# A change to a kernel

A Trainium2 kernel in Tile. Each change is traced through the code before it is run; then its result is given, and at the end why.

## The inputs

From the reference program:

~~~python
D_MODEL = 1024
BATCH = 1
SEQ = 2048
DEPTH = 1
DEC_BATCH = 8
DEC_SEQ = 16
PAST_LEN = 1024
CHUNK = 64
A_HEADS = 8
A_HEAD_DIM = 64
A_WIDTH = A_HEADS * A_HEAD_DIM
A_BAND_CHUNKS = 8
A_WINDOW = A_BAND_CHUNKS * CHUNK
A_BAND = A_WINDOW + CHUNK
MAX_REL = 256
B_HEADS = 4
B_HEAD_DIM = 64
B_WIDTH = B_HEADS * B_HEAD_DIM
CONV_W = 4
C_WIDTH = D_MODEL - A_WIDTH - B_WIDTH
C_GROUP = 16
C_GROUPS = C_WIDTH // C_GROUP
C_STATE = 64
D_FF = 4 * D_MODEL
IN_SIZES = (A_WIDTH, A_WIDTH, A_WIDTH, 3 * B_WIDTH, B_HEADS, B_HEADS, B_WIDTH, C_WIDTH)
IN_WIDTH = 3 * A_WIDTH + 4 * B_WIDTH + 2 * B_HEADS + C_WIDTH
DN_ALPHA = (2.0 * DEPTH) ** 0.25
DN_BETA = (8.0 * DEPTH) ** -0.25
LN_EPS = 1e-5
RMS_EPS = 1e-6
NEG_INF = -1e30
kernel_name = 'hymba_streaming_encoder_step'
_first_inputs = setup_inputs
_narrow_inputs = setup_inputs
~~~

The reference program's inputs, by name, type and shape:

~~~text
x_prompt: float32 [1, 2048, 1024]
x_sample: float32 [8, 16, 1024]
cache_a_k: float32 [1, 8, 512, 8, 64]
cache_a_v: float32 [1, 8, 512, 8, 64]
state_b_conv: float32 [1, 8, 3, 768]
state_b_ssm: float32 [1, 8, 4, 64, 64]
state_c_re: float32 [1, 8, 16, 64]
state_c_im: float32 [1, 8, 16, 64]
w_in: float32 [1, 1024, 2824]
a_rel_bias: float32 [1, 8, 513]
b_conv_w: float32 [1, 4, 768]
b_conv_b: float32 [1, 768]
b_a_log: float32 [1, 4]
b_dt_bias: float32 [1, 4]
b_norm_w: float32 [1, 64]
c_a_re: float32 [1, 16, 64]
c_a_im: float32 [1, 16, 64]
c_log_dt: float32 [1, 16]
c_b_re: float32 [1, 16, 64, 16]
c_b_im: float32 [1, 16, 64, 16]
c_c_re: float32 [1, 16, 16, 64]
c_c_im: float32 [1, 16, 16, 64]
c_d: float32 [1, 16, 16]
c_glu_w: float32 [1, 256, 256]
c_glu_b: float32 [1, 256]
w_out: float32 [1, 1024, 1024]
ln1_g: float32 [1, 1024]
ln1_b: float32 [1, 1024]
w_up: float32 [1, 1024, 4096]
b_up: float32 [1, 4096]
w_down: float32 [1, 4096, 1024]
ln2_g: float32 [1, 1024]
ln2_b: float32 [1, 1024]
~~~

## The kernel

This version passes the check below. Parts that the changes do not touch are left out, as marked.

~~~python
import math
from contextlib import ExitStack
import numpy as np
import concourse.bass as bass
import concourse.tile as tile
from concourse import mybir
F32 = mybir.dt.float32
F32R = mybir.dt.float32r
BF16 = mybir.dt.bfloat16
I32 = mybir.dt.int32
AF = mybir.ActivationFunctionType
OP = mybir.AluOpType
AX = mybir.AxisListType
PSUM = bass.MemoryType.PSUM
DM = 1024
SEQ = 2048
NT = 2176
NTILE = 17
ALPHA = 2.0 ** 0.25
# ... lines 20 to 33 stand in the diff
        self.nc, self.tc, self.A = nc, tc, A
        self.es = ExitStack()
    def pool(self, name, bufs, space=None, es=None, side=None):
        kw = {"space": space} if space is not None else {}
        if side:
            kw["side"] = side
        if space != bass.MemoryType.DRAM:
            kw["reuse_waits"] = "tile"
        return (es or self.es).enter_context(self.tc.tile_pool(name=name, bufs=bufs, **kw))
    def split(self, hi, lo, src):
        nc = self.nc
        nc.scalar.copy(hi, src)
        nc.vector.tensor_tensor(lo, src, hi.bitcast(F32), OP.subtract)
    def mm3(self, out, lh, ll, rh, rl, first, last):
        mm = self.nc.tensor.matmul
        mm(out, lh, rh, start=first, stop=False)
        mm(out, lh, rl, start=False, stop=False)
        mm(out, ll, rh, start=False, stop=last)
# ... lines 52 to 55 left out
    def run(self, upto=99):
        nc, A = self.nc, self.A
        with self.es:
# ... lines 59 to 61 left out
            def parts(name, rows):
                return [d.tile([rows, T], F32, name=f"{name}{j}") for j, (_, T, _) in enumerate(PARTS)]
            self.bT = parts("bT", 768)
            TA = (512, 512, 512, 640)
            self.qT, self.kT = ([d.tile([512, T], F32, name=f"{n}{j}") for j, T in enumerate(TA)]
                                for n in ("qT", "kT"))
            self.gT = parts("gT", 256)
            self.vS = [d.tile([T, 512], F32, name=f"vS{j}") for j, T in enumerate(TA)]
# ... lines 70 to 77 left out
            self.mixT = d.tile([1024, NT], F32, name="mixT")
            self.x1 = d.tile([NT, DM], F32, name="x1")
# ... lines 80 to 85 left out
            if upto < 4:
                self.wes.close()
            if upto >= 4:
                with ExitStack() as fes:
                    self.w_out(fes)
# ... lines 91 to 96 left out
    def merge(self, *streams):
        now = [[0.0, i, g, p] for i, (g, p) in enumerate(streams)]
        while now:
            s = min(now)
            try:
                s[0] += next(s[2]) * s[3]
            except StopIteration:
                now.remove(s)
    def mix(self, upto):
        nc, A = self.nc, self.A
        bes, ses = ExitStack(), ExitStack()
        self.bp = self.pool("bp", 3, PSUM, es=bes, side="right")
        self.brp = self.pool("brp", 1, PSUM, es=bes, side="right")
        self.pp = self.pool("pp", 2, PSUM, es=ses)
        self.s5p = self.pool("s5p", 2, PSUM, es=ses)
        self.flip = 0
        self.parts_done = 0
        deltanet = self.deltanet()
        self.s5c = self.pool("s5c", 1, es=ses)
        with ExitStack() as es:
            dense = self.project1(es)
            next(dense)
            self.s5_setup()
            for _ in range(5):
                next(dense)
# ... lines 122 to 137 stand in the diff
        bes.close()
    def deltanet(self):
        gates = -1
        def ready(t):
            return self.parts_done > min(t // 6, 2)
        for t in [0, 2, 4, 6, 8, 10, 16, 12, 14]:
            n = 1 if t == 16 else 2
            while not ready(t + n - 1):
                yield 0.1
# ... lines 147 to 151 left out
            for i in range(n):
                st.append(self.b_pre(t + i, blk, i))
                yield 1
            TU = self.b_inverse(st, blk)
            for x, (T, U) in zip(st, TU()):
# ... lines 157 to 163 left out
                yield 1
# ... lines 165 to 167 left out
    def p_pools(self, es, n):
        self.xp = self.pool(f"xp{n}", 1, es=es)
        self.xr_p = self.pool(f"xr{n}", 6 if n == 1 else 2, es=es)
        self.w_p = self.pool(f"wp{n}", 3, es=es)
        self.st_p = self.pool(f"st{n}", 2, es=es)
    def weights(self, src, n=256):
        out = []
        for a in range(2):
            wr = self.w_p.tile([128, 4, n], F32, name="wr", tag="wr", bufs=2)
            self.nc.sync.dma_start(wr, src[:, a * 4:a * 4 + 4])
            for b in range(0, 4, 2):
                wh = self.w_p.tile([128, 2, n], F32R, name="wh", tag="wh", bufs=5)
                wl = self.w_p.tile([128, 2, n], F32R, name="wl", tag="wl", bufs=5)
# ... lines 181 to 183 left out
    def load_x(self, t0, groups):
        x = {}
        for z, (n0, n) in enumerate(groups):
            for k in range(8):
                h = self.xp.tile([128, n], F32R, name=f"xh{k}{z}", tag=f"xh{k}{z}")
                l = self.xp.tile([128, n], F32R, name=f"xl{k}{z}", tag=f"xl{k}{z}")
                xr = self.xr_p.tile([128, n], F32, name="xr", tag="xr")
                self.nc.sync.dma_start(xr, self.A["xT"][k * 128:(k + 1) * 128, t0 + n0:t0 + n0 + n])
                self.split(h, l, xr)
                x[k, z] = (h, l)
        return x
    def feat(self, idx, x, groups, out, by_group=False, w=None):
        w = w or self.weights(self.A["w_inA"][idx])
        todo = [(m, z) for m in range(2) for z in range(len(groups))]
        if by_group:
            todo.sort(key=lambda mz: mz[1])
        for m, z in todo:
            n = groups[z][1]
            ms = slice(m * 128, (m + 1) * 128)
            ps = self.pp.tile([128, 512], F32, name="pps", tag="pp")
            for k in range(8):
                self.mm3(ps[:, :n], w[k][0][:, ms], w[k][1][:, ms], *x[k, z], k == 0, k == 7)
            out(m, z, ps[:, :n])
    def to_rows(self, dst, r0, c0, groups, scale=None):
        def out(m, z, ps):
            n0, n = groups[z]
            st = self.st_p.tile([128, n], F32, name="st", tag="st")
            self.evac(st, ps, scale)
            self.nc.sync.dma_start(dst[r0 + m * 128:r0 + (m + 1) * 128, c0 + n0:c0 + n0 + n], st)
        return out
    def tok(self, src, nw, x, groups, out):
        w = self.weights(src, nw)
        for t in range(sum(n for _, n in groups) // 128):
            z, o = divmod(t, groups[0][1] // 128)
            ts = slice(o * 128, o * 128 + 128)
            ps = self.pp.tile([128, 512], F32, name="pps", tag="pp")
            for k in range(8):
                h, l = x[k, z]
                self.mm3(ps[:, :nw], h[:, ts], l[:, ts], *w[k], k == 0, k == 7)
            st = self.st_p.tile([128, nw], F32, name="st", tag="st")
            self.evac(st, ps[:, :nw])
            out(t, st)
    def project1(self, es):
        nc, A = self.nc, self.A
# ... lines 228 to 230 left out
        for j, (t0, T, groups) in enumerate(PARTS):
            w = self.weights(A["w_inA"][0])
            x = self.load_x(t0, groups)
            def keep_u(m, z, ps):
                n0, n = groups[z]
                c0 = (t0 + n0) // 16
# ... lines 237 to 239 left out
            def keep_v(t, st):
                v, rows = self.at_a(self.vS, t0 // 128 + t)
                nc.sync.dma_start(v[rows, 0:256], st[:, :256])
                nc.sync.dma_start(self.baS[j][t * 128:t * 128 + 128], st[:, 256:264])
            self.feat(0, x, groups, keep_u, by_group=True, w=w)
            yield 2
            self.tok(A["w_inG"], 264, x, groups, keep_v)
            yield 2
            for i in range(3):
                self.feat(1 + i, x, groups, self.to_rows(self.bT[j], i * 256, 0, groups))
# ... lines 250 to 274 stand in the diff
    def at_a(self, parts, t):
        j = min(t // 4, 3)
        return parts[j], slice((t - 4 * j) * 128, (t - 4 * j) * 128 + 128)
    def rsqrt(self, pool, x, n, tag):
        V = self.nc.vector
# ... lines 280 to 288 left out
        for _ in range(3):
# ... lines 290 to 300 left out
    def b_consts(self, es):
        nc, A = self.nc, self.A
        V = nc.vector
        c = self.bc = self.pool("bc", 1, es=es, side="right")
# ... lines 305 to 320 left out
        with ExitStack() as tes:
            tp = self.pool("bct", 1, es=tes, side="right")
# ... lines 323 to 332 left out
        self.egt16 = c.tile([128, 4, 8], F32, name="egt16")
# ... lines 334 to 338 left out
    def b_gates(self, j):
        nc = self.nc
        V, mm = nc.vector, nc.tensor.matmul
        t0, T, _ = PARTS[j]
        t0, n = t0 // 128, T // 128
# ... lines 344 to 365 left out
        ps = self.bp.tile([128, 512], F32, name="bps", tag="b", bufs=2)
# ... lines 367 to 388 left out
        ps = self.bp.tile([128, 512], F32, name="bps", tag="b", bufs=2)
# ... lines 390 to 397 left out
    def t2(self, name, tag="pa"):
        return self.bw.tile([128, 4, 128], F32, name=name, tag=tag, bufs=5 if tag == "pa" else 1)
    def b_pre(self, t0, blk, bi):
        nc, A = self.nc, self.A
        V, mm = nc.vector, nc.tensor.matmul
# ... lines 403 to 405 left out
        T = n * 128
# ... lines 407 to 447 left out
        for i in range(n):
            t = t0 + i
            ts = slice(i * 128, (i + 1) * 128)
# ... lines 451 to 474 left out
        st = []
        for i in range(n):
# ... lines 477 to 508 left out
            pv = ps.rearrange("p (f t) -> p f t", f=4)
# ... lines 510 to 513 left out
            for q in range(2):
                r = slice(q * 64, q * 64 + 64)
                ps = bp.tile([128, 512], F32, name="bps", tag="b", bufs=2)
                pv = ps[:, 0:256].rearrange("p (k h i) -> p k h i", k=2, h=2)
# ... lines 518 to 531 left out
    def b_inverse(self, st, blk):
        nc = self.nc
        V = nc.vector
        bw = self.bw
        P = len(st) * 32
        Ti = bw.tile([P, 2, 16, 16], F32, name="Ti", tag="Ti", bufs=1)
        tp = bw.tile([P, 256], F32, name="tp", tag="tp")
# ... lines 539 to 547 left out
        def load():
            for i, s in enumerate(st):
                k = s["t"] % NDIAG
                TU = bw.tile([128, 2, 4, 128], F32, name="TU", tag="TU", bufs=3)
                for u in range(2):
                    nc.sync.dma_start(self.diag_ap(self.tD[u, k]), Ti[i * 32:(i + 1) * 32, u])
                    nc.sync.dma_start(TU[:, u], self.heads_ap(self.tD[u, k]))
                yield TU[:, 0], TU[:, 1]
        return load
    def b_solve(self, s, T, U):
        nc = self.nc
        V, mm = nc.vector, nc.tensor.matmul
# ... lines 560 to 581 left out
        ps = bp.tile([128, 512], F32, name="bqs", tag="q", bufs=1)
        for p in range(2):
            nc.tensor.transpose(ps[:, p * 128:(p + 1) * 128],
                                ws[:, 2 * p:2 * p + 2].rearrange("p a d -> p (a d)"), self.ident)
        nc.scalar.copy(wT, ps[:, 0:256].rearrange("p (a t) -> p a t", a=2))
        s["X"], s["wT"] = R, wT
    def b_rec(self, st, o):
        nc = self.nc
        V, mm = nc.vector, nc.tensor.matmul
        S = self.S
        for i, s in enumerate(st):
            t, X, wT, qdT, qkT, kd = (s[k] for k in ("t", "X", "wT", "qdT", "qkT", "kd"))
            vn = self.bw.tile([128, 4, 64], F32, name="vn", tag="vn", bufs=2)
            for c in range(2):
                r = slice(c * 64, c * 64 + 64)
# ... lines 597 to 599 left out
                V.tensor_tensor(vn[r], X[r, :, 0:64], ps[r, 0:256].rearrange("p (h e) -> p h e", h=4), OP.subtract)
# ... lines 601 to 609 left out
                for h in range(4):
                    q = slice((h % 2) * 64, (h % 2) * 64 + 64)
# ... lines 612 to 615 left out
    def b_rec_sample(self, s, o):
        nc, A = self.nc, self.A
        V, mm = nc.vector, nc.tensor.matmul
        p_ = self.bw
# ... lines 620 to 628 stand in the diff
            r = slice(c * 64, c * 64 + 64)
            V.tensor_copy(qkf[r, :, r], qkT[r])
        def through(ps, src, last):
            for p in range(2):
                Sb, xm = t4k("Sb"), t4k("xm")
                nc.gpsimd.memset(Sb, 0.0)
# ... lines 635 to 641 stand in the diff
                    mm(ps[:, p * 128:(p + 1) * 128], xm[:, b], Sb[:, b], start=b == 0, stop=last and b == 7)
                if not last:
                    for h in (2 * p, 2 * p + 1):
                        mm(ps[:, h * 64:(h + 1) * 64], qkf[:, h], vn[:, h], start=False, stop=h % 2 == 1)
        ps = self.brp.tile([128, 512], F32, name="brs", tag="r")
        through(ps, wT, True)
        vn = p_.tile([128, 4, 64], F32, name="vns", tag="vn", bufs=2)
        V.tensor_tensor(vn, X[:, :, 0:64], ps[:, 0:256].rearrange("p (h e) -> p h e", h=4), OP.subtract)
        ps = self.brp.tile([128, 512], F32, name="brs", tag="r")
        through(ps, qdT, False)
        nc.scalar.copy(o[:, 0], ps[:, 0:256].rearrange("p (h e) -> p h e", h=4))
        for p in range(2):
            ps = self.brp.tile([128, 512], F32, name="brs", tag="r")
            for q in range(2):
                h = 2 * p + q
                r = slice(q * 64, q * 64 + 64)
                vm = self.t2("vm").rearrange("p a b -> p (a b)").rearrange("p (b e) -> p b e", b=8)
# ... lines 659 to 667 stand in the diff
        bw, bp = self.bw, self.bp
        T = n * 128
# ... lines 670 to 676 left out
        V.tensor_tensor(sq, of, rn.unsqueeze(2).to_broadcast([128, n * 4, 64]), OP.mult)
        g = bw.tile([128, 2, T], F32, name="gt", tag="po", bufs=4)
        gsrc, gs = self.at(self.gT, t0)
        gs = slice(gs.start, gs.start + T)
# ... lines 681 to 684 left out
        ps = self.brp.tile([128, 512], F32, name="brs", tag="r")
        for f in range(2):
            for i in range(n):
                nc.tensor.transpose(ps[:, f * T + i * 128:f * T + (i + 1) * 128],
                                    sq[:, i * 4 + 2 * f:i * 4 + 2 * f + 2].rearrange("p a e -> p (a e)"), self.ident)
        V.scalar_tensor_tensor(th, ps[:, 0:2 * T].rearrange("p (f t) -> p f t", f=2), self.nw, g, OP.mult, OP.mult)
        nc.sync.dma_start(self.mixT[512:768, t0 * 128:t0 * 128 + T].rearrange("(f p) t -> p f t", p=128), th)
    def s5_setup(self):
        nc = self.nc
        V = nc.vector
        c = self.s5c
        tes = ExitStack()
        tp = self.pool("s5t", 1, es=tes, side="right")
        are, aim, ldt = self.ld(tp, "s5_are"), self.ld(tp, "s5_aim"), self.ld(tp, "s5_ldt")
        x1b, x2b = self.ld(tp, "s5_x1b"), self.ld(tp, "s5_x2b")
# ... lines 700 to 702 left out
        def t16(name):
            return tp.tile([128, 16], F32, name="s5t_" + name)
# ... lines 705 to 709 left out
        kk, r, s, co, ab = t16("kk"), t16("r"), t16("s"), t16("co"), t16("ab")
# ... lines 711 to 735 left out
        den, l1, n1, n2, cr, ci = t16("den"), t16("l1"), t16("n1"), t16("n2"), t16("cr"), t16("ci")
# ... lines 737 to 763 left out
        def cmul(dr, di, ar, ai, br, bi, n):
            if n > 1:
                br, bi = br.to_broadcast([128, n, 16]), bi.to_broadcast([128, n, 16])
# ... lines 767 to 785 left out
        t2 = tp.tile([128, 16, 64], F32, name="s5tw")
# ... lines 787 to 813 left out
        hs, h1 = self.ld(tp, "s5_h0s"), tp.tile([128, 16, 8], F32, name="s5h1")
# ... lines 815 to 821 left out
    def s5(self):
        nc, A = self.nc, self.A
        V, mm = nc.vector, nc.tensor.matmul
        psum = self.s5_psum
        G = 2
# ... lines 827 to 832 left out
        for gb in range(16 // G):
# ... lines 834 to 876 left out
            pv = ps[:, :G * NC5].rearrange("p (a c) -> p a c", a=G)
# ... lines 878 to 917 left out
        dp = self.pool("s5gd", 2, es=ges, side="right")
# ... lines 919 to 924 left out
        for b in range(8):
            ts = slice(b * 2, b * 2 + 2)
            z = []
            for m in range(2):
                y = dp.tile([128, 2, NC5], F32, name="yq", tag=f"yq{m}")
# ... lines 930 to 932 left out
                w = dp.tile([128, 2, NC5], F32, name="gw", tag="gw")
# ... lines 934 to 939 left out
            for m in range(2):
                ps = psum()
# ... lines 942 to 944 left out
                w = dp.tile([128, 2, NC5], F32, name="gs", tag="gs")
                nc.scalar.activation(w, ps[:, :2 * NC5].rearrange("p (t c) -> p t c", t=2), AF.Tanh,
                                     bias=glb[:, m:m + 1])
                V.scalar_tensor_tensor(oc[m][:, :, ts].rearrange("p c t -> p t c"), w, 1.0, z[m], OP.add, OP.mult)
            yield 0.4
        for m in range(2):
            nc.sync.dma_start(self.mixT[768 + m * 128:768 + (m + 1) * 128, :],
                              oc[m].rearrange("p c t -> p (c t)"))
        ges.close()
    def attention(self, es):
        nc, A = self.nc, self.A
        c = self.pool("ac", 1, es=es, side="right")
        self.ak = self.pool("ak", 2, es=es, side="right")
        self.asp = self.pool("asp", 4, PSUM, es=es, side="right")
        self.sc = self.pool("sc", 1, es=es)
        self.sw = self.pool("sw", 1, es=es)
# ... lines 961 to 970 stand in the diff
        nc.gpsimd.memset(nb[64:128, :, 0:64], 1e30)
        self.kst, self.vt = {}, {}
        self.sample_setup(es)
        todo = []
        for i in range(16):
# ... lines 976 to 981 left out
                self.w_part(i - 2)
            if 1 <= i <= 8:
# ... lines 984 to 991 stand in the diff
    def a_kblock(self, b):
# ... lines 993 to 999 stand in the diff
                r, o = slice(q * 64, q * 64 + 64), slice(64 - q * 64, 128 - q * 64)
                hi = ks[r, q::2, ts]
                nc.scalar.copy(hi, kr[r])
                nc.vector.tensor_tensor(ks[o, q::2, ts], kr[r], hi.bitcast(F32), OP.subtract)
        self.kst[b] = ks
    def a_tile(self, i):
        nc = self.nc
        V = nc.vector
        aw = self.aw
        b, r = divmod(i, 4)
        if r == 0:
            self.a_kblock(b)
        v = aw.tile([128, 512], F32, name="vt", tag="vt", bufs=6)
# ... lines 1013 to 1019 stand in the diff
        for q in range(2):
            rr, o = slice(q * 64, q * 64 + 64), slice(64 - q * 64, 128 - q * 64)
            nc.scalar.copy(qd[rr, q::2], qr[rr])
            nc.scalar.copy(qd[o, q::2], qr[rr])
            V.tensor_tensor(ql[rr], qr[rr], qd[rr, q::2].bitcast(F32), OP.subtract)
        j0 = max(0, i - 4)
        return dict(i=i, qd=qd, ql=ql, vt=[self.vt[j] for j in range(j0, i + 1)], kst=dict(self.kst), ob=None)
    def a_scores(self, t, p):
        nc = self.nc
        V, mm = nc.vector, nc.tensor.matmul
        aw = self.aw
        i, qd, ql, kst = t["i"], t["qd"], t["ql"], t["kst"]
# ... lines 1032 to 1035 left out
        P = aw.tile([128, 2, 640], F32, name="P", tag="P", bufs=3)
        st = aw.tile([128, 4], F32, name="st", tag="ast", bufs=4)
        for q in range(2):
            h = 2 * p + q
            rr = slice(q * 64, q * 64 + 64)
            x = P[:, q, 0:128 * nk]
            nb = self.nb[:, h, 640 - 128 * nk:640]
# ... lines 1043 to 1047 left out
            for ks, c0, c1, d0, x0, n in segs:
                ps = self.asp.tile([128, 512], F32, name="aps", tag="s")
                mm(ps[:, c0:c1], qd[:, h], ks[:, h, c0:c1], start=True, stop=False)
                mm(ps[:, c0:c1], ql[rr, p], ks[rr, h, c0:c1], start=False, stop=True)
                V.tensor_tensor_reduce(x[:, x0:x0 + n], ps[:, d0:d0 + n], nb[:, x0:x0 + n], 1.0, low,
# ... lines 1053 to 1061 left out
    def a_values(self, t, p, P):
        nc = self.nc
        V, mm = nc.vector, nc.tensor.matmul
        aw = self.aw
        i, vt = t["i"], t["vt"]
        nk = len(vt)
        if t["ob"] is None:
            t["ob"] = self.aop.tile([128, 4, 128], F32, name="aob", tag="o")
        ob = t["ob"]
        PT = aw.tile([128, 10, 128], F32, name="PT", tag="PT")
        units = [(q, j) for j in range(nk) for q in range(2)]
        for u in range(0, len(units), 4):
            m = units[u:u + 4]
            ps = self.atp.tile([128, 512], F32, name="tps", tag="t")
            for k, (q, j) in enumerate(m):
                nc.tensor.transpose(ps[:, k * 128:(k + 1) * 128], P[:, q, j * 128:(j + 1) * 128], self.ident)
            src = ps[:, 0:len(m) * 128].rearrange("p (k t) -> p k t", t=128)
            if (u // 4) % 2 == 0:
                nc.scalar.copy(PT[:, u:u + len(m)], src)
            else:
                V.tensor_copy(PT[:, u:u + len(m)], src)
        for k, (q, j) in enumerate(units):
            h = 2 * p + q
            mm(ob[q * 64:q * 64 + 64, p], vt[j][:, h * 64:(h + 1) * 64], PT[:, k], start=j == 0, stop=j == nk - 1)
        if p == 3:
            os_ = aw.tile([128, 4, 128], F32, name="aos", tag="aos", bufs=1)
            nc.scalar.copy(os_, ob)
            nc.sync.dma_start(self.mixT[0:512, i * 128:(i + 1) * 128].rearrange("(f p) t -> p f t", p=128), os_)
    def sample_setup(self, es):
        nc, A = self.nc, self.A
        c = self.sc
        nb = self.snb = c.tile([128, 528], F32, name="nbs")
        rv = self.aw.tile([128, 528], F32, name="rvs", tag="PT")
        r = A["relrev"]
        for h in range(8):
            nc.sync.dma_start(rv[h * 16:(h + 1) * 16], bass.AP(
                tensor=r.tensor, offset=r.offset + h * 767 + 112, ap=[[1, 16], [1, 528]]))
# ... lines 1099 to 1105 stand in the diff
    def a_sample(self, b):
        nc, A = self.nc, self.A
        V, mm = nc.vector, nc.tensor.matmul
        w = self.sw
        o0 = 512 + b * 16
        bs = slice(b * 16, b * 16 + 16)
        K = w.tile([128, 4, 528], F32, name="sK", tag="sK")
        nc.sync.dma_start(K[:, :, 0:512], A["ckT"][b])
        nc.sync.dma_start(K[:, :, 512:528], self.kT[3][:, o0:o0 + 16].rearrange("(f p) t -> p f t", p=128))
        vt = w.tile([128, 4, 512], F32, name="sV", tag="sV")
# ... lines 1116 to 1122 stand in the diff
        P = w.tile([128, 528], F32, name="sP", tag="sP")
        st = w.tile([128, 4], F32, name="sst", tag="sst")
        low = 3e38
        for z in range(2):
            zs = slice(z * 264, (z + 1) * 264)
            ps = self.asp.tile([128, 512], F32, name="aps", tag="s")
            for p in range(4):
                mm(ps[p * 32:p * 32 + 32, 0:264], Qb[:, p], K[:, p, zs], start=True, stop=True)
            V.tensor_tensor_reduce(P[:, zs], ps[:, 0:264], self.snb[:, zs], 1.0, low, OP.add, OP.min, st[:, 0:1])
            low = st[:, 0:1]
# ... lines 1133 to 1139 stand in the diff
        nc.scalar.copy(PT[:, 0:4], ps.rearrange("p (k t) -> p k t", t=128))
        ps = self.atp.tile([128, 512], F32, name="tps", tag="t")
        nc.tensor.transpose(ps[0:16, 0:128], P[:, 512:528], self.ident)
        V.tensor_copy(PT[0:16, 4], ps[0:16, 0:128])
        ob = self.aop.tile([128, 4, 128], F32, name="aob", tag="o")
        for h in range(8):
            out = ob[(h % 2) * 64:(h % 2) * 64 + 64, h // 2, 0:16]
            hs, qs = slice(h * 64, h * 64 + 64), slice(h * 16, h * 16 + 16)
            for j in range(4):
# ... lines 1149 to 1155 stand in the diff
        for i in range(2):
            V.bn_stats(bs[:, i], y[:, i * 512:(i + 1) * 512])
        mv = pool.tile([128, nc.vector.BN_AGGR_DIM], F32, name=tag + "mv", tag=tag + "mv")
        V.bn_aggr(mv, bs)
# ... lines 1160 to 1166 stand in the diff
        a = self.A[name]
        self.nc.sync.dma_start(t, bass.AP(tensor=a.tensor, offset=a.offset, ap=[[0, 128], [1, DM]]))
        return t
    def w_load(self, es):
        nc, A = self.nc, self.A
        wp = self.pool("wo", 1, es=es)
        self.woh, self.wol = (wp.tile([128, 8, DM], F32R, name="wo" + q) for q in "hl")
# ... lines 1174 to 1222 stand in the diff
        self.nc.sync.dma_start(wr, self.A["w_dnL" if down else "w_upL"][c, :, k])
        h = self.fw.tile([128, 1024], F32R, name=q + "h", tag=q + "h")
# ... lines 1225 to 1230 stand in the diff
        self.fxq.append(self.pool("fx1", 1, es=es))
        hp = self.pool("fh", 1, es=es)
# ... lines 1233 to 1239 stand in the diff
        g, b = self.bc_rows(cp, "ln2_g"), self.bc_rows(cp, "ln2_b")
        t0 = 0
        blocks = []
# ... lines 1243 to 1270 stand in the diff
            x4 = xs
            ys = []
            for i in range(nt):
# ... lines 1274 to 1279 stand in the diff
                    for k in range(4):
# ... lines 1281 to 1286 stand in the diff
                        zs = slice(z * n, (z + 1) * n)
                        ps = up.tile([128, 512], F32, name="fup", tag="fu")
                        for k in range(8):
                            ws = slice((k % 2) * 512 + m * 128, (k % 2) * 512 + m * 128 + 128)
                            self.mm3(ps[:, :n], wu[k // 2][0][:, ws], wu[k // 2][1][:, ws], x4[z][0][:, k], x4[z][1][:, k],
                                     k == 0, k == 7)
                        r = ep.tile([128, n], F32, name="fre", tag="fre")
                        nc.scalar.activation(r, ps[:, :n], AF.Relu, bias=bu[:, c * 4 + m:c * 4 + m + 1])
# ... lines 1295 to 1317 stand in the diff
    c["c_ident"] = np.eye(128, dtype=np.float32)
    sg = np.ones((128, 2), np.float32)
# ... lines 1320 to 1322 left out
    J, I = i[:, None], i[None, :]
# ... lines 1324 to 1330 left out
    J, I = i[:, None] % 64, i[None, :64]
# ... lines 1332 to 1336 left out
def layout(inp):
    a = {k: np.asarray(v) for k, v in inp.items()}
    d = host_consts()
    x = np.concatenate([a["x_prompt"].reshape(SEQ, DM), a["x_sample"].reshape(128, DM)], 0)
    d["x"] = x
    d["xT"] = np.ascontiguousarray(x.T)
    w = a["w_in"][0]
# ... lines 1344 to 1346 left out
    d["w_inA"] = np.stack([chunk(c0, 256) for c0 in cols])
# ... lines 1348 to 1353 left out
    br, bi = a["c_b_re"][0].transpose(1, 0, 2), a["c_b_im"][0].transpose(1, 0, 2)
# ... lines 1355 to 1390 left out
    A = {}
    for name, a in arrays.items():
        A[name] = nc.dram_tensor("in_" + name, a.shape, mybir.dt.from_np(a.dtype), kind="ExternalInput").ap()
    for name, shape in OUTS.items():
        A[name] = nc.dram_tensor("out_" + name, shape, F32, kind="ExternalOutput").ap()
# ... lines 1396 to 1413 left out
~~~

## The check

Each version is built for the chip and then run in the instruction-level simulator with its race detector on. The run must end, and the outputs must be finite and agree with the reference within bounds. A version can fail by a data race, a semaphore race, a deadlock, NaN or inf, wrong values, a read of memory that it has not written, or a refusal by the build. The simulator fills memory that was never written with NaN and refuses most reads of bytes that still belong to an earlier tile. Tile gives a tile its slot at its first write; tiles of one tag take their slots in the order in which the code first writes them, while other ready work may be reordered; a deadlock over slots is found when the kernel is built.

## Change 1, to the kernel above

~~~diff
--- before.py
+++ after.py
@@ -20,14 +20,14 @@
 PARTS = ((0, 768, ((0, 384), (384, 384))),
          (768, 768, ((0, 384), (384, 384))),
          (1536, 640, ((0, 384), (384, 256))))
-PARTS_A = ((0, 512, 0, 0), (512, 512, 1, 0), (1024, 512, 2, 0), (1536, 384, 3, 0), (1920, 256, 3, 384))
 NC5 = 136
 HPITCH = 8 * (16 * 128 + 16)
 NDIAG = 4
 AHEAD = 2
 PACE1 = 2
+PACE1B = 1.0
 PACE_B = 1.0
-PACE_C = 2.0
+PACE_C = 1.2
 KPITCH = 23 * 16
 class K:
     def __init__(self, nc, tc, A):
@@ -122,16 +122,16 @@
             self.parts_done = 1
             self.b_consts(bes)
             self.b_pools(bes)
-            for i in range(12):
-                next(dense)
-                if i % 6 == 5:
+            due = 0.0
+            for i, _ in enumerate(dense):
+                if i in (5, 11):
                     self.parts_done += 1
-                for _ in range(PACE1):
+                due += PACE1 if i < 12 else PACE1B
+                while due >= 1:
                     next(deltanet)
-            for _ in dense:
-                pass
+                    due -= 1
         with ExitStack() as es:
-            self.merge((self.project2(es), 1.0), (deltanet, PACE_B), (self.s5(), PACE_C))
+            self.merge((self.project2_all(es), 1.0), (deltanet, PACE_B), (self.s5(), PACE_C))
         nc.sync.dma_start(A["o_k"], self.kT[3])
         nc.sync.dma_start(A["o_v"], self.vS[3])
         ses.close()
@@ -250,25 +250,27 @@
                 yield 2
             self.feat(8, x, groups, self.to_rows(self.gT[j], 0, 0, groups), by_group=True)
             yield 2
+            if j == 2:
+                yield from self.project2(3, x, groups)
         for m in range(2):
             for g in range(8):
                 nc.sync.dma_start(self.uS[m * 8 + g].rearrange("(s h) c -> h s c", h=16), up[m][g * 16:g * 16 + 16])
-    def project2(self, es):
-        nc, A = self.nc, self.A
+    def project2(self, j, x, groups):
+        n = sum(n for _, n in groups)
+        def keep_v(t, st):
+            self.nc.sync.dma_start(self.vS[j][t * 128:t * 128 + 128, 256:512], st)
+        for a in range(2):
+            self.feat(6 + a, x, groups, self.to_rows(self.kT[j], a * 256, 0, groups))
+            yield n / 384
+        self.tok(self.A["w_inA"][9], 256, x, groups, keep_v)
+        yield n / 384
+        for a in range(2):
+            self.feat(4 + a, x, groups, self.to_rows(self.qT[j], a * 256, 0, groups, -0.125))
+            yield n / 384
+    def project2_all(self, es):
         self.p_pools(es, 2)
-        for t0, n, j, o in PARTS_A:
-            groups = ((0, n),)
-            x = self.load_x(t0, groups)
-            def keep_v(t, st):
-                nc.sync.dma_start(self.vS[j][o + t * 128:o + t * 128 + 128, 256:512], st)
-            for a in range(2):
-                self.feat(6 + a, x, groups, self.to_rows(self.kT[j], a * 256, o, groups))
-                yield n / 384
-            self.tok(A["w_inA"][9], 256, x, groups, keep_v)
-            yield n / 384
-            for a in range(2):
-                self.feat(4 + a, x, groups, self.to_rows(self.qT[j], a * 256, o, groups, -0.125))
-                yield n / 384
+        for j in range(3):
+            yield from self.project2(j, self.load_x(j * 512, ((0, 512),)), ((0, 512),))
     def at(self, parts, t, rows=None):
         j, i = divmod(t, 6)
         return parts[j], slice(i * 128, i * 128 + 128)
@@ -620,9 +622,10 @@
         X, wT, qdT, qkT, kd = (s[k] for k in ("X", "wT", "qdT", "qkT", "kd"))
         def t4k(name):
             return p_.tile([128, 2, 4, 128], F32, name=name, tag="TU", bufs=3).rearrange("p a b c -> p (a b) c")
-        Sc = t4k("Sc").rearrange("p a c -> p (a c)").rearrange("p (a b e) -> p a b e", a=2, b=8)
+        Sc = [self.t2("Sc").rearrange("p a b -> p (a b)").rearrange("p (b e) -> p b e", b=8) for _ in range(2)]
         for q in range(2):
-            nc.sync.dma_start(Sc[q * 64:(q + 1) * 64], A["b_s0"][q])
+            for p in range(2):
+                nc.sync.dma_start(Sc[p][q * 64:(q + 1) * 64], A["b_s0"][q, :, p])
         qkf = self.t2("qkf")
         nc.gpsimd.memset(qkf, 0.0)
         for c in range(2):
@@ -635,7 +638,7 @@
                 nc.gpsimd.memset(xm, 0.0)
                 for q in range(2):
                     r = slice(q * 64, q * 64 + 64)
-                    V.tensor_copy(Sb[r, :, r], Sc[r, p])
+                    V.tensor_copy(Sb[r, :, r], Sc[p][r])
                 for b in range(8):
                     nc.gpsimd.tensor_copy(xm[:, b, b * 16:b * 16 + 16], src[:, p, b * 16:b * 16 + 16])
                 for b in range(8):
@@ -659,9 +662,10 @@
                 V.tensor_tensor(vm, vn[:, h:h + 1].to_broadcast([128, 8, 64]),
                                 self.sel16.unsqueeze(2).to_broadcast([128, 8, 64]), OP.mult)
                 mm(ps[r], kd[:, h], vm.rearrange("p b e -> p (b e)"), start=True, stop=True)
-                V.tensor_tensor(Sc[r, p], Sc[r, p], self.egt16[r, h].unsqueeze(2).to_broadcast([64, 8, 64]), OP.mult)
-                V.tensor_tensor(Sc[r, p], Sc[r, p], ps[r].rearrange("p (b e) -> p b e", b=8), OP.add)
-        nc.sync.dma_start(A["o_ss"], Sc)
+                V.tensor_tensor(Sc[p][r], Sc[p][r], self.egt16[r, h].unsqueeze(2).to_broadcast([64, 8, 64]), OP.mult)
+                V.tensor_tensor(Sc[p][r], Sc[p][r], ps[r].rearrange("p (b e) -> p b e", b=8), OP.add)
+        for p in range(2):
+            nc.sync.dma_start(A["o_ss"][:, p], Sc[p])
     def b_out(self, t0, n, o):
         nc = self.nc
         V = nc.vector
@@ -961,10 +965,10 @@
         self.aw = self.pool("aw", 2, es=es)
         self.atp = self.pool("atp", 3, PSUM, es=es)
         self.aop = self.pool("aop", 1, PSUM, es=es)
-        nb = self.nb = c.tile([128, 8, 640], F32, name="nb")
+        nb = self.nb = c.tile([128, 8, 640], F32, name="nb", tag="nb")
         r = A["relrev"]
         for h in range(8):
-            rv = c.tile([128, 640], F32, name="rv", tag="rv")
+            rv = self.aw.tile([128, 1024], F32, name="rv", tag="qd")[:, 0:640]
             nc.sync.dma_start(rv, bass.AP(tensor=r.tensor, offset=r.offset + h * 767, ap=[[1, 128], [1, 640]]))
             nc.scalar.activation(nb[:, h], rv[:, ::-1], AF.Copy, scale=-1.0)
         nc.gpsimd.memset(nb[0:64, :, 576:640], 1e30)
@@ -984,8 +988,13 @@
                 self.a_sample(i - 1)
                 if i == 8:
                     nc.sync.dma_start(self.mixT[0:512, SEQ:NT].rearrange("(f p) t -> p f t", p=128), self.sos)
+        w0 = c.tile([128, 5, 8, 128], F32, name="w0", tag="nb")
         for x in todo:
             self.a_values(*x)
+        self.y0 = self.wp.tile([128, 8, 128], F32, name="y0", tag="wor")
+        h, l = (w0[:, i].bitcast(F32R) for i in (1, 2))
+        self.w_in(0, w0[:, 0], self.y0, h, l)
+        self.w_tile(0, self.y0, h, l, lambda: self.asp.tile([128, 512], F32, name="aps", tag="s"))
     def tsplit(self, parts, t):
         src, sl = self.at_a(parts, t)
         return src[:, sl].rearrange("(f p) t -> p f t", p=128)
@@ -993,7 +1002,7 @@
         nc = self.nc
         ks = self.ak.tile([128, 8, 512], F32R, name="kst", tag="kst")
         for i in range(4):
-            kr = self.ak.tile([128, 4, 128], F32, name="kr", tag="kr", bufs=1)
+            kr = self.ak.tile([128, 4, 128], F32, name="kr", tag="kr", bufs=2)
             nc.sync.dma_start(kr, self.tsplit(self.kT, b * 4 + i))
             ts = slice(i * 128, (i + 1) * 128)
             for q in range(2):
@@ -1013,7 +1022,7 @@
         vsrc, sl = self.at_a(self.vS, i)
         nc.sync.dma_start(v, vsrc[sl])
         self.vt[i] = v
-        qr = aw.tile([128, 4, 128], F32, name="qr", tag="qr", bufs=1)
+        qr = aw.tile([128, 4, 128], F32, name="qr", tag="qr", bufs=2)
         nc.sync.dma_start(qr, self.tsplit(self.qT, i))
         qd = aw.tile([128, 8, 128], F32R, name="qd", tag="qd")
         ql = aw.tile([128, 4, 128], F32R, name="ql", tag="ql")
@@ -1099,7 +1108,7 @@
         nc.gpsimd.tensor_scalar(nb, rv[:, ::-1], -1.0, None, OP.mult)
         self.sqr = c.tile([128, 4, 128], F32, name="sqr")
         nc.sync.dma_start(self.sqr, self.tsplit(self.qT, 16))
-        self.sQ = [c.tile([128, 4, 32], F32, name=f"sQ{i}") for i in range(2)]
+        self.sQ = [c.tile([128, 4, 32], F32, name=f"sQ{i}") for i in range(1)]
         for q in self.sQ:
             nc.gpsimd.memset(q, 0.0)
         self.sos = c.tile([128, 4, 128], F32, name="sos")
@@ -1116,7 +1125,7 @@
         nc.sync.dma_start(vt, A["cv"][b].rearrange("(j p) n -> p j n", p=128))
         vn = w.tile([16, 512], F32, name="sVn", tag="sVn")
         nc.sync.dma_start(vn, self.vS[3][o0:o0 + 16])
-        Qb = self.sQ[b % 2]
+        Qb = self.sQ[0]
         for q in range(2):
             rr = slice(q * 64, q * 64 + 64)
             nc.gpsimd.tensor_copy(Qb[rr, :, q * 16:q * 16 + 16], self.sqr[rr, :, bs])
@@ -1133,7 +1142,7 @@
         nc.scalar.activation(P, P, AF.Exp, scale=-1.0, bias=st[:, 0:1], accum_out=st[:, 1:2])
         V.reciprocal(st[:, 2:3], st[:, 1:2])
         V.tensor_scalar(P, P, st[:, 2:3], None, OP.mult)
-        PT = w.tile([128, 5, 128], F32, name="sPT", tag="sPT")
+        PT = self.aw.tile([128, 10, 128], F32, name="sPT", tag="PT")
         ps = self.atp.tile([128, 512], F32, name="tps", tag="t")
         for j in range(4):
             nc.tensor.transpose(ps[:, j * 128:(j + 1) * 128], P[:, j * 128:(j + 1) * 128], self.ident)
@@ -1149,7 +1158,7 @@
                 mm(out, vt[:, j, hs], PT[:, j, qs], start=j == 0, stop=False)
             mm(out, vn[:, hs], PT[0:16, 4, qs], start=False, stop=True)
         V.tensor_copy(self.sos[:, :, bs], ob[:, :, 0:16])
-    def layer_norm(self, pool, y, g, b, tag):
+    def layer_norm(self, pool, y, g, b, tag, eng=None):
         nc = self.nc
         V = nc.vector
         bs = pool.tile([128, 2, nc.vector.BN_STATS_DIM], F32, name=tag + "bs", tag=tag + "bs")
@@ -1160,7 +1169,7 @@
         ve = pool.tile([128, 1], F32, name=tag + "ve", tag=tag + "ve")
         V.tensor_scalar(ve, mv[:, 1:2], 1e-5, None, OP.add)
         rn = self.rsqrt(pool, ve, 1, tag)
-        V.scalar_tensor_tensor(y, y, mv[:, 0:1], g, OP.subtract, OP.mult)
+        (eng or V).scalar_tensor_tensor(y, y, mv[:, 0:1], g, OP.subtract, OP.mult)
         V.scalar_tensor_tensor(y, y, rn, b, OP.mult, OP.add)
     def bc_rows(self, pool, name):
         t = pool.tile([128, DM], F32, name="row_" + name)
@@ -1174,49 +1183,60 @@
         self.wp = wp
     def w_part(self, k):
         nc = self.nc
+        wr = self.wp.tile([128, DM], F32, name="wor", tag="wor")
+        nc.sync.dma_start(wr, self.A["w_out"][k * 128:(k + 1) * 128])
         for n in range(2):
             ns = slice(n * 512, (n + 1) * 512)
-            wr = self.wp.tile([128, 512], F32, name="wor", tag="wor")
-            nc.sync.dma_start(wr, self.A["w_out"][k * 128:(k + 1) * 128, ns])
-            self.split(self.woh[:, k, ns], self.wol[:, k, ns], wr)
+            self.split(self.woh[:, k, ns], self.wol[:, k, ns], wr[:, ns])
     def w_out(self, es):
         nc, A = self.nc, self.A
         V = nc.vector
         self.fw = self.pool("fw", 4, es=es, side="right")
         self.fxq = [self.pool("fx0", 1, es=es, side="right")]
         wes = self.wes
+        self.ftp = self.pool("ftp", 2, PSUM, es=es, side="right")
         rp = self.pool("wor", 2, es=wes)
         cp = self.pool("wog", 1, es=wes)
-        pp = self.pool("wops", 2, PSUM, es=wes)
-        g = b = None
-        wh, wl = self.woh, self.wol
+        pp = self.pool("wops", 4, PSUM, es=wes)
         self.wpre = []
-        for t in range(NTILE):
-            ts = slice(t * 128, (t + 1) * 128)
-            mr = rp.tile([128, 8, 128], F32, name="mr", tag="mr")
-            nc.sync.dma_start(mr, self.mixT[:, ts].rearrange("(k p) t -> p k t", p=128))
-            mh = rp.tile([128, 8, 128], F32R, name="mh", tag="mh")
-            ml = rp.tile([128, 8, 128], F32R, name="ml", tag="ml")
-            self.split(mh, ml, mr)
-            x = rp.tile([128, DM], F32, name="xres", tag="xres", bufs=1)
-            nc.sync.dma_start(x, A["x"][ts])
-            ps = pp.tile([128, DM], F32, name="wops", tag="wops")
-            for n in range(2):
-                ns = slice(n * 512, (n + 1) * 512)
-                for k in range(8):
-                    self.mm3(ps[:, ns], mh[:, k], ml[:, k], wh[:, k, ns], wl[:, k, ns], k == 0, k == 7)
-            y = rp.tile([128, DM], F32, name="y1", tag="y1")
-            for n in range(2):
-                ns = slice(n * 512, (n + 1) * 512)
-                V.scalar_tensor_tensor(y[:, ns], x[:, ns], ALPHA, ps[:, ns], OP.mult, OP.add)
+        self.fx0 = self.f_x(0, 6)
+        y0, g = self.y0, None
+        for t in range(1, NTILE + 1):
+            if t < NTILE:
+                mr, y, mh, ml = (rp.tile([128, 8, 128], F32 if i < 2 else F32R, name=n, tag=n)
+                                 for i, n in enumerate(("mr", "y1", "mh", "ml")))
+                self.w_in(t, mr, y, mh, ml)
             if g is None:
                 g, b = self.bc_rows(cp, "ln1_g"), self.bc_rows(cp, "ln1_b")
-            self.layer_norm(rp, y, g, b, "l1")
-            nc.sync.dma_start(self.x1[ts], y)
-            if 8 <= t < 16:
-                k = t - 8
+            self.w_norm(t - 1, y0, rp, g, b)
+            if 9 <= t < NTILE:
+                k = t - 9
                 self.wpre.append(self.f_weights(rp, "mr", k // 4, 0, k % 4))
+            if NTILE - 3 <= t < NTILE:
+                self.f_load(0, [t - NTILE + 3], self.fx0)
+            if t < NTILE:
+                self.w_tile(t, y, mh, ml, lambda: pp.tile([128, 512], F32, name="wops", tag="wops"))
+                y0 = y
         wes.close()
+    def w_in(self, t, mr, y, mh, ml):
+        nc = self.nc
+        ts = slice(t * 128, (t + 1) * 128)
+        nc.sync.dma_start(mr, self.mixT[:, ts].rearrange("(k p) t -> p k t", p=128))
+        self.split(mh, ml, mr)
+        nc.sync.dma_start(y.rearrange("p k t -> p (k t)"), self.A["x"][ts])
+    def w_tile(self, t, y, mh, ml, psum):
+        wh, wl = self.woh, self.wol
+        y = y.rearrange("p k t -> p (k t)")
+        for n in range(2):
+            ns = slice(n * 512, (n + 1) * 512)
+            ps = psum()
+            for k in range(8):
+                self.mm3(ps, mh[:, k], ml[:, k], wh[:, k, ns], wl[:, k, ns], k == 0, k == 7)
+            self.nc.vector.scalar_tensor_tensor(y[:, ns], y[:, ns], ALPHA, ps, OP.mult, OP.add)
+    def w_norm(self, t, y, pool, g, b):
+        y = y.rearrange("p k t -> p (k t)")
+        self.layer_norm(pool, y, g, b, "l1")
+        self.nc.sync.dma_start(self.x1[t * 128:(t + 1) * 128], y)
     def f_weights(self, pool, tag, down, c, k):
         q = "wd" if down else "wu"
         wr = pool.tile([128, 1024], F32, name="fwr", tag=tag)
@@ -1225,6 +1245,33 @@
         l = self.fw.tile([128, 1024], F32R, name=q + "l", tag=q + "l")
         self.split(h, l, wr)
         return h, l
+    def f_x(self, t0, nt):
+        n = nt * 64
+        return [None, None, n]
+    def f_half(self, xs, z):
+        if xs[z] is None:
+            xs[z] = [self.fxq[z].tile([128, 8, xs[2]], F32R, name=f"fx{q}{z}", tag=f"fx{q}{z}") for q in "hl"]
+        return xs[z]
+    def f_load(self, t0, tiles, xs):
+        n = xs[2]
+        for i in tiles:
+            x = self.fxq[0].tile([128, DM], F32, name="fx", tag="fx")
+            self.nc.sync.dma_start(x, self.x1[(t0 + i) * 128:(t0 + i + 1) * 128])
+            for hb in range(2):
+                ps = self.ftp.tile([128, 512], F32, name="ftps", tag="ft")
+                for k in range(4):
+                    kk = hb * 4 + k
+                    self.nc.tensor.transpose(ps[:, k * 128:(k + 1) * 128], x[:, kk * 128:(kk + 1) * 128], self.ident)
+                pv = ps.rearrange("p (k t) -> p k t", k=4)
+                a = i * 128
+                while a < (i + 1) * 128:
+                    z = a // n
+                    e = min((i + 1) * 128, (z + 1) * n)
+                    hb4 = slice(hb * 4, hb * 4 + 4)
+                    h, l = self.f_half(xs, z)
+                    self.split(h[:, hb4, a - z * n:e - z * n], l[:, hb4, a - z * n:e - z * n],
+                               pv[:, :, a - i * 128:e - i * 128])
+                    a = e
     def ffn(self, es):
         nc, A = self.nc, self.A
         V = nc.vector
@@ -1233,7 +1280,6 @@
         ep = self.pool("fe", 2, es=es)
         cp = self.pool("fc", 1, es=es)
         rp = self.pool("fr", 2, es=es)
-        tp = self.pool("ftp", 2, PSUM, es=es, side="right")
         up = self.pool("fup", 3, PSUM, es=es, side="right")
         dp = self.pool("fdp", 3, PSUM, es=es, side="right")
         bu = self.ld(cp, "b_up")
@@ -1243,28 +1289,8 @@
         for nt in (6, 6, 5):
             blocks.append((t0, nt))
             t0 += nt
-        def load(t0, nt):
-            n = nt * 64
-            x4 = [[self.fxq[z].tile([128, 8, n], F32R, name=f"fx{q}{z}", tag=f"fx{q}{z}") for q in "hl"] for z in range(2)]
-            for i in range(nt):
-                x = self.fxq[0].tile([128, DM], F32, name="fx", tag="fx")
-                nc.sync.dma_start(x, self.x1[(t0 + i) * 128:(t0 + i + 1) * 128])
-                for hb in range(2):
-                    ps = tp.tile([128, 512], F32, name="ftps", tag="ft")
-                    for k in range(4):
-                        kk = hb * 4 + k
-                        nc.tensor.transpose(ps[:, k * 128:(k + 1) * 128], x[:, kk * 128:(kk + 1) * 128], self.ident)
-                    pv = ps.rearrange("p (k t) -> p k t", k=4)
-                    a = i * 128
-                    while a < (i + 1) * 128:
-                        z = a // n
-                        e = min((i + 1) * 128, (z + 1) * n)
-                        hb4 = slice(hb * 4, hb * 4 + 4)
-                        self.split(x4[z][0][:, hb4, a - z * n:e - z * n], x4[z][1][:, hb4, a - z * n:e - z * n],
-                                   pv[:, :, a - i * 128:e - i * 128])
-                        a = e
-            return x4
-        xs = load(*blocks[0])
+        xs = self.fx0
+        self.f_load(0, range(3, 6), xs)
         for bi, (t0, nt) in enumerate(blocks):
             T = nt * 128
             n = T // 2
@@ -1274,6 +1300,20 @@
                 y = cp.tile([128, DM], F32, name=f"fy{i}", tag=f"fy{i}")
                 nc.sync.dma_start(y, self.x1[(t0 + i) * 128:(t0 + i + 1) * 128])
                 ys.append(y)
+            def f_down(i, c, hs, wd):
+                ts = slice(i * 128, (i + 1) * 128)
+                for z in range(2):
+                    zs = slice(z * 512, (z + 1) * 512)
+                    ps = dp.tile([128, 512], F32, name="fdp", tag="fd")
+                    for k in range(4):
+                        self.mm3(ps, hs[k][0][:, ts], hs[k][1][:, ts], wd[k][0][:, zs], wd[k][1][:, zs], k == 0, k == 3)
+                    if c == 0:
+                        V.scalar_tensor_tensor(ys[i][:, zs], ys[i][:, zs], ALPHA, ps, OP.mult, OP.add)
+                    else:
+                        V.tensor_tensor(ys[i][:, zs], ys[i][:, zs], ps, OP.add)
+                if c == 7:
+                    self.layer_norm(rp, ys[i], g, b, "l2", nc.gpsimd if i < nt - 1 else None)
+                    nc.sync.dma_start(A["o_y"][(t0 + i) * 128:(t0 + i + 1) * 128], ys[i])
             for c in range(8):
                 wu, wd = [], []
                 for down, dst in enumerate((wu, wd)):
@@ -1281,6 +1321,9 @@
                         dst.append(self.wpre.pop(0) if self.wpre else self.f_weights(rp, "fwr", down, c, k))
                 hs = []
                 hs = [[hp.tile([128, T], F32R, name=f"h{q}{m}", tag=f"h{q}{m}") for q in "hl"] for m in range(4)]
+                last = c == 7
+                if last and bi + 1 < len(blocks):
+                    xs = self.f_x(*blocks[bi + 1])
                 for z in range(2):
                     for m in range(4):
                         hh, hl = hs[m]
@@ -1295,23 +1338,15 @@
                         nc.scalar.activation(hh[:, zs], r, AF.Square)
                         nc.gpsimd.tensor_tensor(r, r, r, OP.mult)
                         V.tensor_tensor(hl[:, zs], r, hh[:, zs].bitcast(F32), OP.subtract)
-                if c == 7 and bi + 1 < len(blocks):
-                    xs = load(*blocks[bi + 1])
-                for i in range(nt):
-                    ts = slice(i * 128, (i + 1) * 128)
-                    for z in range(2):
-                        zs = slice(z * 512, (z + 1) * 512)
-                        ps = dp.tile([128, 512], F32, name="fdp", tag="fd")
-                        for k in range(4):
-                            self.mm3(ps, hs[k][0][:, ts], hs[k][1][:, ts], wd[k][0][:, zs], wd[k][1][:, zs],
-                                     k == 0, k == 3)
-                        if c == 0:
-                            V.scalar_tensor_tensor(ys[i][:, zs], ys[i][:, zs], ALPHA, ps, OP.mult, OP.add)
-                        else:
-                            V.tensor_tensor(ys[i][:, zs], ys[i][:, zs], ps, OP.add)
-                    if c == 7:
-                        self.layer_norm(rp, ys[i], g, b, "l2")
-                        nc.sync.dma_start(A["o_y"][(t0 + i) * 128:(t0 + i + 1) * 128], ys[i])
+                    if last:
+                        if bi + 1 < len(blocks):
+                            m = blocks[bi + 1][1]
+                            self.f_load(blocks[bi + 1][0], range(m // 2) if z == 0 else range(m // 2, m), xs)
+                        for i in range(nt // 2) if z == 0 else range(nt // 2, nt):
+                            f_down(i, c, hs, wd)
+                if not last:
+                    for i in range(nt):
+                        f_down(i, c, hs, wd)
 def host_consts():
     i = np.arange(128)
     c = {}
~~~

### Trace

1. Hunks, in order.
 - Constants: `PARTS_A` goes, `PACE1B` appears, `PACE_C` becomes 1.2.
 - `mix`: paced loop over `dense`; `project2_all` joins the merge.
 - `project1` runs `project2(3, x, groups)` for j == 2; `project2_all` does j = 0..2.
 - `b_rec_sample`: `Sc` moves from tag `TU` to two `t2` tiles, tag `pa`.
 - `attention`: `nb` gets tag `nb`, `rv` moves to `aw` tag `qd`; the tail adds `w0` (tag `nb`) and `y0` (tag `wor`).
 - `kr`, `qr` go to bufs 2; `sQ` shrinks to one; `sPT` moves to `aw` tag `PT`.
 - `layer_norm` gains `eng`; `w_part` loads whole rows; `w_out` is pipelined by one tile; `ftp` opens there.
 - `f_load`/`f_half`/`f_x` replace `load`; `f_down` splits the last chunk by half.

2. `mix` counts. Each j of `project1` yields 6 times (u, tok, three bT, gT). One `next(dense)` plus five consumes j = 0, and `parts_done = 1`. Then i = 0..5 is j = 1 and i = 6..11 is j = 2, so `if i in (5, 11)` raises `parts_done` to 2 and 3 after the matching stores were traced. Trips 12..16 are the five yields of `project2(3)`. The `for` runs to exhaustion, so the `uS` stores after the j loop are still emitted, before `self.s5()`. `deltanet` gets 12*2 + 5 = 29 steps; 17 tiles give at least two yields each on the printed lines (one in the `b_pre` loop, one in the solve loop), 34 or more, so `next` does not hit StopIteration.

3. Coverage of kT, qT, vS. `TA` is (512, 512, 512, 640). j = 3 uses x at t0 = 1536 with groups (384, 256), column origin 0, total 640: full. j = 0..2 load `j * 512`, width 512: full. In `tok`, t = 0..4 with divmod by 3 gives z = 0,0,0,1,1 and o = 0,1,2,0,1, in range. `keep_v` writes columns 256:512, and the older `keep_v` writes 0:256 of the same rows. `o_k` and `o_v` follow. Nothing is left unwritten. Whether a left-out line names `PARTS_A` cannot be seen; `at_a` does not.

4. `Sc`. `t2` is [128, 4, 128], 512 elements, viewed as b = 8, e = 64. Old `Sc[q*64:...]` took `b_s0[q]`, of shape [64, 2, 8, 64], so `[q, :, p]` is [64, 8, 64]. `o_ss[:, p]` is [128, 8, 64]. Shapes agree. Slots: is `pa` with 5 enough? Held over the function: two `Sc` and `qkf`, then one `vm` at a time while the `Sc` pair lives to the store. That is 4, or 5 if R of `b_solve` is also a `pa` tile; `qkf` may go before the `vm` tiles. Lines that allocate R, qkT and kd are left out; what is printed shows no sixth holder. `TU` needs now only `Sb` and `xm` of its 3 slots.

5. `rv` in tag `qd`: [128, 1024] F32 is 4096 bytes, equal to `qd` [128, 8, 128]. The DMA fills 0:640 and the activation reads exactly 0:640. `self.aw` is opened above it. `sPT` in tag `PT` is the same [128, 10, 128] as `PT` in `a_values`; entries 0:4 are copied whole and entry 4 on 16 partitions, which are what the matmuls read. One `sQ`: the per-b copies overwrite the same diagonal cells, and the zeros outside remain from the memset; the rewrite for b + 1 waits on readers of b through the tile dependencies.

6. `w0`: 5*8*128 = 5120 elements, equal to `nb` 8*640. Could it reuse `nb` too early? Its first write is the DMA in `w_in`, traced after every `a_scores`; `nb`'s release depends on all its readers, and none is printed after. Only blocks 0, 1, 2 are used: block 0 by DMA, 1 by `nc.scalar.copy(hi, src)`, 2 by the subtract. The F32R bitcast views are written as F32R before matmul. `y0` takes the `wor` slot, released by the last `w_part`, and is read in `w_norm(0)` before `wes.close()`, so pool `wo` outlives it. mixT columns 0:128 have rows 0:512 from `a_values` of tile 0, the rest from `b_out` and `s5`; all precede. PSUM comes from `asp`, still open, one bank per half.

7. `w_out` by hand. t = 1: `w_in(1)`, g and b loaded, `w_norm(0)`, `w_tile(1)`, y0 = y. t = 2: `y1` takes the second slot, `w_norm(1)`. t = 3: `y1` needs the slot of y(1), whose last reader is the store in `w_norm(1)`, traced at t = 2. No cycle. t = 16: `w_norm(15)`, `w_tile(16)`; t = 17: `w_norm(16)`. Is each y complete before norm? `w_tile(t)` updates both halves in the trip before. `wpre`: t = 9..16 gives k = 0..7, four up then four down, matching the pops. `f_load` at t = 14, 15, 16 takes tiles 0, 1, 2 of x1, stored at t = 1..3.
 Halves: n = 384, tiles 0..2 end at 384, so only z = 0 and `fxq[0]`; `fxq[1]` does not exist yet and is not indexed.

8. PSUM: `ftp` 2 + `wops` 4 one-bank tiles = 6; in `ffn` 2 + 3 + 3 = 8. SBUF in `w_out`: `xres` 4096 leaves, `wor` gains 2048: net smaller. In attention: +2048 each for `wor`, `kr`, `qr`, minus 2560 (`rv`), 512 (`sQ`), 2560 (`sPT`): +512 bytes. The total cannot be formed, since left-out lines hold some tiles; growth is small.

9. `ffn`. `f_load(0, range(3, 6))` covers columns 384..768, all z = 1, after `fx1` opens, so block 0 has both halves. For c = 7, `xs` is rebound while `x4` keeps the old list. After z = 0 matmuls: next nt = 6 loads tiles 0..2 (z 0 only); next nt = 5, n = 320, loads tiles 0, 1 up to 256 (z 0 only). The new `fxh0` waits for old z = 0 reads, already traced. After z = 1: tiles 2..4; tile 2 spans 256..384 and splits at 320, both halves by then free. `m` is rebound only after its loop ended.
 `f_down` for z = 0: nt = 6 tiles 0..2, columns below 384 written; nt = 5 tiles 0, 1, below 256 of 320 written. The rest after z = 1. All tiles get c = 7 exactly once, before `ys` is rebound.

10. `nc.gpsimd.scalar_tensor_tensor` takes y, `mv[:, 0:1]` and g, all SBUF, out to SBUF; the PSUM ban is not touched. The Trainium skill gives no list that forbids this instruction on GpSimd, and does not state that it is allowed either. The following vector op reads y written on another engine, a dependency that Tile's semaphores carry. Work stays within each core's own partitions.

11. Weighing. No step reached a failure. The riskiest new access is `w0` and `y0` in the slots of `nb` and `wor`; it closes because `self.w_in(0, w0[:, 0], self.y0, h, l)` is traced after the last reader of both. Residual doubts are the GpSimd instruction, five `pa` slots and 512 bytes of space. The forecast is a pass.

Verdict before the run: it passes the check (chance of passing: 77 in 100).

### Result

The version was refused by the build.

~~~text
ValueError: I-20710: Engine Pool is invalid for TensorScalarPtr instruction. Must be DVE. A scalar_tensor_tensor runs only on the Vector engine (DVE), and the compiler refuses the program. Use nc.vector.scalar_tensor_tensor
  line 92, in run: self.ffn(fes)
  line 1346, in ffn: f_down(i, c, hs, wd)
  line 1315, in f_down: self.layer_norm(rp, ys[i], g, b, "l2", nc.gpsimd if i < nt - 1 else None)
  line 1172, in layer_norm: (eng or V).scalar_tensor_tensor(y, y, mv[:, 0:1], g, OP.subtract, OP.mult)
~~~

## Trying a fix

The build refuses a TensorScalarPtr instruction on Pool: a `scalar_tensor_tensor` runs only on the Vector engine. In `ffn`, `f_down` at `c == 7` passes `nc.gpsimd` to `layer_norm` whenever `i < nt - 1`, and the changed line `(eng or V).scalar_tensor_tensor(y, y, mv[:, 0:1], g, OP.subtract, OP.mult)` then issues that instruction on Pool. The first such call, at tile 0, stops the build. Operands in SBUF do not help, since the engine itself is refused. The repair can keep the mean subtraction and the multiplication by `g` on GpSimd in a form it takes. Two `tensor_tensor` instructions do so, with the mean broadcast along the row. A `tensor_scalar` with a pointer scalar could meet the same refusal. No other printed GpSimd call is a `scalar_tensor_tensor`.

~~~diff
--- before.py
+++ after.py
@@ -1170,5 +1170,9 @@
         V.tensor_scalar(ve, mv[:, 1:2], 1e-5, None, OP.add)
         rn = self.rsqrt(pool, ve, 1, tag)
-        (eng or V).scalar_tensor_tensor(y, y, mv[:, 0:1], g, OP.subtract, OP.mult)
+        if eng is None:
+            V.scalar_tensor_tensor(y, y, mv[:, 0:1], g, OP.subtract, OP.mult)
+        else:
+            eng.tensor_tensor(y, y, mv[:, 0:1].to_broadcast([128, DM]), OP.subtract)
+            eng.tensor_tensor(y, y, g, OP.mult)
         V.scalar_tensor_tensor(y, y, rn, b, OP.mult, OP.add)
     def bc_rows(self, pool, name):
~~~

GpSimd `tensor_tensor` already stands in `ffn` as `nc.gpsimd.tensor_tensor(r, r, r, OP.mult)`, so the engine accepts the instruction. The arithmetic stays (y - mean) * g, all operands lie in SBUF, and no tile is added. Tile orders the two in-place writes and the Vector write after them. The new risk is the broadcast second operand on GpSimd. The larger one is a fault hidden by the early stop, such as a slot deadlock or a race in the rearranged attention tail. Chance of passing: 82 in 100.

The patched version passed the check.

The pass confirms that the build accepts both GpSimd `tensor_tensor` instructions, the broadcast mean included, and that no hidden fault follows in the simulator; the patched version was not run on a chip. It does not test the caution about `tensor_scalar` with a pointer scalar. The patch cures the fault for the check and keeps this work on GpSimd, giving up only the fused form: two instructions replace one.

## Why change 1 failed

The engine alone decides: a `scalar_tensor_tensor` is legal only on the Vector engine, as the build's message states. Before the change the line named `V`, which protected every call. The `"l1"` call in `w_norm` is still protected, since it passes no engine and `eng` stays None, and so is the last tile of each block in `ffn`. The line after it in `layer_norm` always names `V`.

On a chip. The build refuses this version, so no program exists and nothing reaches a chip.

The trace in hindsight. Step 10 visited the very instruction, `nc.gpsimd.scalar_tensor_tensor`, and let it go. It checked that `y`, `mv[:, 0:1]` and `g` lie in SBUF, found no list that forbids the instruction on GpSimd, and went on to data dependencies. Not having found a ban was treated as near to legality. Step 11 then listed the instruction as a residual doubt and still forecast a pass.

The printed code gave a hint, though not a proof: every other printed `scalar_tensor_tensor` is issued on `V` or `self.nc.vector`, while the printed GpSimd compute calls are `memset`, `tensor_copy`, `tensor_scalar` and `tensor_tensor`. An instruction with a per-partition scalar and two tensors, moved to an engine on which no printed line runs it, deserved more weight than the `w0` and `y0` slots that step 11 called the riskiest.

To carry over. When a change moves an instruction to another engine, check that this instruction is allowed on that engine, not only that its operands are in reachable memory; `scalar_tensor_tensor` is refused on GpSimd and must stay on the Vector engine or be split into instructions that GpSimd takes.
